# A change to a kernel

A Trainium2 kernel in Tile. Each change is traced through the code before it is run; then its result is given, and at the end why.

## The inputs

From the reference program:

~~~python
D_MODEL = 2048
BATCH = 1
SEQ = 512
DEPTH = 1
DEC_BATCH = 8
DEC_SEQ = 8
PAST_LEN = 2048
PAGE_SIZE = 128
N_BRANCH = 4
BRANCH_W = D_MODEL // 2
A_HD = 64
A_HEADS = BRANCH_W // A_HD
A_DECAY_LORA = 64
A_AAA_LORA = 64
B_HD = 64
B_HEADS = BRANCH_W // B_HD
B_KV_HEADS = B_HEADS // 8
WINDOW = 128
ROPE_THETA = 10000.0
C_HEADS = 8
C_V = BRANCH_W // C_HEADS
C_QK = C_V // 2
C_CONV = 4
D_HEADS = 8
D_QK = BRANCH_W // D_HEADS
D_V = BRANCH_W // D_HEADS
CHUNK = 64
LN_EPS = 1e-5
NEG_INF = -1e30
ALPHA = (2 * DEPTH) ** 0.25
BETA = (8 * DEPTH) ** -0.25
A_COLS = 3 * BRANCH_W + A_DECAY_LORA + A_AAA_LORA
B_COLS = (B_HEADS + 2 * B_KV_HEADS) * B_HD
C_CONV_COLS = 2 * C_HEADS * C_QK
C_COLS = C_CONV_COLS + C_HEADS * C_V + 2 * C_HEADS
D_COLS = D_HEADS * (2 * D_QK + D_V)
MIX_COLS = A_COLS + B_COLS + C_COLS + D_COLS
IN_COLS = MIX_COLS + N_BRANCH * BRANCH_W + N_BRANCH * D_MODEL
kernel_name = 'hybrid_rwkv7_swa_mlstm_retention_step'
_first_inputs = setup_inputs
~~~

The reference program's inputs, by name, type and shape:

~~~text
x_prompt: float32 [1, 512, 2048]
x_sample: float32 [8, 8, 2048]
state_rwkv_S: float32 [1, 8, 16, 64, 64]
state_rwkv_shift: float32 [1, 8, 3200]
cache_swa_k: float32 [1, 8, 128, 2, 64]
cache_swa_v: float32 [1, 8, 128, 2, 64]
state_mlstm_C: float32 [1, 8, 8, 64, 128]
state_mlstm_n: float32 [1, 8, 8, 64]
state_mlstm_m: float32 [1, 8, 8]
state_mlstm_conv: float32 [1, 8, 3, 1024]
state_ret_S: float32 [1, 8, 8, 128, 128]
w_in: float32 [1, 2048, 21904]
a_mu: float32 [1, 3200]
a_w0: float32 [1, 1024]
a_w_up: float32 [1, 64, 1024]
a_a0: float32 [1, 1024]
a_a_up: float32 [1, 64, 1024]
a_k_k: float32 [1, 1024]
a_k_a: float32 [1, 1024]
a_r_k: float32 [1, 16, 64]
a_ln_g: float32 [1, 1024]
a_ln_b: float32 [1, 1024]
b_sinks: float32 [1, 16]
c_conv_w: float32 [1, 4, 1024]
c_conv_b: float32 [1, 1024]
c_i_bias: float32 [1, 8]
c_f_bias: float32 [1, 8]
c_ln_g: float32 [1, 1024]
c_ln_b: float32 [1, 1024]
d_ln_g: float32 [1, 1024]
d_ln_b: float32 [1, 1024]
w_branch: float32 [1, 4, 1024, 2048]
w_out: float32 [1, 2048, 2048]
ln_g: float32 [1, 2048]
ln_b: float32 [1, 2048]
~~~

## The kernel

This version passes the check below. Parts that the changes do not touch are left out, as marked.

~~~python
from contextlib import ExitStack
from types import SimpleNamespace
import numpy as np
import concourse.bass as bass
import concourse.tile as tile
from concourse import mybir
from concourse._compat import with_exitstack
FP32 = mybir.dt.float32
F32R = mybir.dt.float32r
ACTF = mybir.ActivationFunctionType
ALU = mybir.AluOpType
AX = mybir.AxisListType
PSUM = bass.MemoryType.PSUM
NOSYNC = mybir.DependencyInfo(mybir.DependencyClass.NoSync, mybir.DependencyReason.DATA)
DRAM = bass.MemoryType.DRAM
P = 128
D = 2048
SEQ = 512
# ... lines 19 to 36 left out
def _tile_columns():
    cols, at = [], {}
    def add(name, idx):
        at[name] = len(cols)
# ... lines 41 to 58 left out
    for i in range(4):
        for j in range(8):
            blk = perm_b[128 * j:128 * j + 128] if i == 1 else 128 * j + r(128)
            add(f"z{i}_{j}", OFF_Z + 1024 * i + blk)
        for c in range(16):
            add(f"g{i}_{c}", OFF_G + 2048 * i + 128 * c + r(128))
# ... lines 65 to 151 left out
def shift_mix(S, pool, ps, col, out, result):
    V, act, tt, stt = S.V, S.act, S.tt, S.stt
# ... lines 154 to 167 left out
    stt(out[:, 0:SEQ], out[:, 0:SEQ], mu, pa[:, 1:1 + SEQ], ALU.mult, ALU.add)
    stt(os, os, mu, sv[:, :, 1:9], ALU.mult, ALU.add)
    return result
def branch_a(S):
    with S.tc.tile_pool(name="bra", bufs=1) as pool:
# ... lines 173 to 175 left out
        a.ask(1, "kr")
        S.pump(FILL_FIRST)
        a.grams(0)
        for j in range(8):
# ... lines 180 to 182 left out
            if j < 6:
                a.ask(j + 2, "kr")
# ... lines 185 to 187 left out
        S.nc.sync.dma_start(out=S.O["o_shift"], in_=S.oshift)
class RwkvBranch:
    HALF = (slice(0, 64), slice(64, P))
# ... lines 191 to 193 left out
    def __init__(self, S, pool):
        self.S, self.pool = S, pool
# ... lines 196 to 198 left out
        S.shift = pool.tile([P, 25, 8], FP32, name="shift")
        nc.sync.dma_start(out=S.shift, in_=S.I["s_shift"])
        S.oshift = pool.tile([P, 25, 9], FP32, name="oshift")
# ... lines 202 to 213 left out
        for h in range(2):
            r = self.HALF[h]
            S.G.tensor_copy(out=self.Z[r, :, h, self.SLOT_I[h]],
                            in_=S.ident[r, r].unsqueeze(1).to_broadcast([64, 9, 64]))
# ... lines 218 to 228 left out
        S = self.S
# ... lines 230 to 241 left out
    def prepare(self, j):
        S, pool, nc = self.S, self.pool, self.S.nc
        V, G, act, tt, stt, mm, tr, pm = S.V, S.G, S.act, S.tt, S.stt, S.mm, S.tr, S.pm
# ... lines 245 to 248 left out
        V.tensor_scalar(out=kk, in0=k, scalar1=S.par("k_k", j), scalar2=None, op0=ALU.mult)
        act(sq, kk, ACTF.Square)
        S.pump(FILL_SQUARES)
        ps = pm()
# ... lines 253 to 272 left out
        V.tensor_tensor_scan(out=cum, data0=self.rm, data1=s1, initial=0.0, op0=ALU.mult, op1=ALU.add)
# ... lines 274 to 282 left out
        for dst, n, c0, c1 in ((nb, P, 0, 4), (nb4, 64, 4, 5)):
            m = 2 * (c1 - c0)
            V.tensor_copy(out=dst[0:n].rearrange("p (h d) -> p h d", h=m),
                          in_=nr[0:n, 2 * c0:2 * c1].unsqueeze(2).to_broadcast([n, m, 64]))
        S.pump(FILL_NORM)
        for c0, c1 in ((0, 4), (4, 5)):
# ... lines 289 to 292 left out
            ts = slice(0, SEQ) if c0 == 0 else slice(SEQ, T)
# ... lines 294 to 296 left out
        stt(t2, ta, 1.0, kk, ALU.add, ALU.mult)
        tt(kk, kk, s1)
        V.tensor_scalar(out=ta, in0=ta, scalar1=-1.0, scalar2=S.pph[:, 16 + j:17 + j], op0=ALU.add, op1=ALU.mult)
        stt(k, ta, 1.0, k, ALU.add, ALU.mult)
# ... lines 301 to 322 left out
    def invert(self, TT, mu, tu, tmp, m12):
        S, n = self.S, 36 * NG
        act, mm, tr, pm, V = S.act, S.mm, S.tr, S.pm, S.V
        for _ in range(ROWS_BEFORE):
            yield 1
        for i in range(HB - 1):
            a = min(i // NG + 1, NJ)
            w = HB - 1 - i
            S.tt(tmp[0:n, 0:a, 0:w], tu[0:n, 0:a, i:i + 1].to_broadcast([n, a, w]),
                 mu[0:n, i, i + 1:HB].unsqueeze(1).to_broadcast([n, a, w]), eng=S.G)
            S.tt(tu[0:n, 0:a, i + 1:HB], tu[0:n, 0:a, i + 1:HB], tmp[0:n, 0:a, 0:w], ALU.subtract, eng=S.G)
            yield 1
        for _ in range(ROWS_STORE):
            yield 1
        td = S.dpool.tile([36, NJ, NG, HB], FP32, tag="td", name="td", bufs=2)
        S.paced(S.nc.sync.dma_start(out=td.rearrange("c a g t -> g c a t"), in_=tu[0:n]))
        for _ in range(ROWS_LOAD):
# ... lines 340 to 345 left out
        for _ in range(ROWS_AFTER):
            yield 1
        t11, g = self.tile("t11", (9, HB)), self.tile("g12", (9, HB))
        up = (slice(0, HB), slice(64, 64 + HB))
        down = (slice(HB, 64), slice(64 + HB, P))
# ... lines 351 to 358 left out
        for _ in range(ROWS_JOIN):
            yield 1
        ps = [pm() for _ in range(2)]
# ... lines 362 to 364 left out
        two = lambda x: x.rearrange("p c t -> p (c t)")
        act(two(g[down[0]]), ps[0][down[0], 0:9 * HB], scale=-1.0)
        V.tensor_scalar(out=two(g[down[1]]), in0=ps[1][down[1], 0:9 * HB], scalar1=-1.0, scalar2=None, op0=ALU.mult)
        for _ in range(ROWS_JOIN):
            yield 1
        ps = [pm() for _ in range(2)]
# ... lines 371 to 379 left out
        for _ in range(ROWS_JOIN):
            yield 1
    def triangle(self, j):
        S, nc, st = self.S, self.S.nc, self.st[j]
        V, act, tt, mm, pm = S.V, S.act, S.tt, S.mm, S.pm
# ... lines 385 to 387 left out
        for c0, n in ((0, 8), (8, 1)):
            S.pump(FILL_PRODUCTS if c0 == 0 else 1)
            ps = [pm() for _ in range(2)]
# ... lines 391 to 396 left out
            for h in range(2):
                rs = self.HALF[h]
                tt(m1[rs, c0:c0 + n], ps[h][rs, 0:64 * n].rearrange("p (c t) -> p c t", c=n),
                   mk[rs].unsqueeze(1).to_broadcast([64, n, 64]))
# ... lines 401 to 413 left out
        nc.sync.dma_start(out=mu[0:36 * NG].rearrange("p a b -> p (a b)"),
                          in_=m1d.unsqueeze(0).broadcast_to([NG, 36, HB * HB]))
        S.side.append(self.invert(self.TT[j % 2], mu, tu, tmp, m12))
    def grams(self, j):
        S, nc, st = self.S, self.S.nc, self.st[j]
        V, G, act, tt, stt, mm, tr, pm = S.V, S.G, S.act, S.tt, S.stt, S.mm, S.tr, S.pm
# ... lines 420 to 430 left out
        for c0, n in ((0, 4), (4, 4), (8, 1)):
            S.pump(2)
            grams = [pm() for _ in range(2)]
            for c in range(n):
                for h in range(2):
                    rs = self.HALF[h]
                    kr = Z[rs, c0 + c, h, 0::2] if h == 0 else Z[rs, c0 + c, h, 0:2]
                    mm(grams[h][:, c * P:c * P + P], bk[rs, c0 + c].rearrange("p a b -> p (a b)"), kr)
            for h in range(2):
# ... lines 440 to 443 left out
                b1 = lambda x: x.unsqueeze(1).to_broadcast([64, n, 64])
                if n > 1:
                    tt(BN[rs, c0:c0 + n, 1 - self.SLOT_B[h]], pv[rs, :, 1], b1(mk[rs, 2]))
                    dst = Z[ri, c0:c0 + n, h, 0::2] if h == 0 else Z[ri, c0:c0 + n, h, 0:2]
                    tt(dst, pv[ri], mk[ri, 1:3].unsqueeze(1).to_broadcast([64, n, 2, 64]))
# ... lines 449 to 489 left out
    def recur(self, j):
        S, nc, st = self.S, self.S.nc, self.st.pop(j)
        V, G, act, tt, stt, mm, tr, pm = S.V, S.G, S.act, S.tt, S.stt, S.mm, S.tr, S.pm
# ... lines 493 to 496 left out
        e8 = S.eye8.rearrange("p (a b) -> p a b", a=8).unsqueeze(3).to_broadcast([P, 8, 8, 8])
        for s in range(2):
            G.tensor_tensor(out=krm[:, :, s].rearrange("p b (a t) -> p b a t", a=8),
                            in0=st["krs"][:, s].rearrange("p (a t) -> p a t", a=8).unsqueeze(1).to_broadcast([P, 8, 8, 8]),
                            in1=e8, op=ALU.mult)
        yt = self.tile("e0", (9, 64))
        two = lambda x: x.rearrange("p a b -> p (a b)")
# ... lines 504 to 509 left out
        for c in range(8):
# ... lines 511 to 523 left out
            for h in range(2):
                rs, ri = self.HALF[h], self.HALF[1 - h]
                cs = slice(64 * h, 64 * h + 64)
                V.tensor_scalar(out=SV[rs, c + 1, h], in0=py[rs, cs], scalar1=dl[rs, c:c + 1], scalar2=None, op0=ALU.mult)
# ... lines 528 to 542 left out
        mr = S.mrow.unsqueeze(2)
        tt(exp[:, 0], pu[:, 0:64].unsqueeze(1).to_broadcast([P, 8, 64]), mr.to_broadcast([P, 8, 64]))
        for h in range(2):
            ri = self.HALF[1 - h]
            G.tensor_tensor(out=exp[ri, 1], in0=self.Vb[ri, h].unsqueeze(1).to_broadcast([64, 8, 64]),
                            in1=mr[ri].to_broadcast([64, 8, 64]), op=ALU.mult)
# ... lines 549 to 553 left out
        ps = pm()
        mm(ps, self.bbd, exp[:, 0].rearrange("p b v -> p (b v)"), stop=False)
        mm(ps, self.kbd, exp[:, 1].rearrange("p b v -> p (b v)"), start=False)
        so = self.tile("e1")[:, 0:SEQ].rearrange("p (b v) -> p b v", b=8)
        for h in range(2):
            rs = self.HALF[h]
            tt(so[rs], ps[rs].rearrange("p (b v) -> p b v", b=8), S0[rs, :, 64 * h:64 * h + 64], ALU.add)
        tt(so, so, dl[:, 8:16].unsqueeze(2).to_broadcast([P, 8, 64]))
        nc.sync.dma_start(out=S.O["o_rwkv"][j], in_=so)
        bst = self.tile("bst", (9, 6))
        mv = self.tile("bmv", (9, 2))
        for c in range(9):
            V.bn_stats(out=bst[:, c], in_=yt[:, c])
            V.bn_aggr(out=mv[:, c], in_=bst[:, c])
        rs_ = S.rstd(self.pool, mv[:, :, 1], 9)
        tt(yt, yt, mv[:, :, 0:1].to_broadcast([P, 9, 64]), ALU.subtract)
        y = self.tile("e2")
        g, b = S.par("a_g", j), S.par("a_b", j)
        for c0, n in ((0, 4), (4, 4), (8, 1)):
            for h in range(2):
                ri = self.HALF[1 - h]
                tt(self.Yn[ri, 0:n, 64 * h:64 * h + 64], yt[ri, c0:c0 + n],
                   rs_[ri, c0:c0 + n].unsqueeze(2).to_broadcast([64, n, 64]))
            S.pump(FILL_OUT if c0 == 0 else 3)
            ps = pm()
            for c in range(n):
                tr(ps[:, c * P:c * P + P], self.Yn[:, c], S.ident)
            pv = ps[:, 0:n * P].rearrange("p (c s t) -> p c s t", c=n, s=2)
            for h in range(2):
                rs = self.HALF[h]
                act(y[rs, c0 * 64:c0 * 64 + n * 64].rearrange("p (c t) -> p c t", c=n), pv[rs, :, 1 - h], ACTF.Identity,
                    scale=g[rs], bias=b[rs])
        tt(y, y, st["bo"], ALU.add)
        S.finish_y(0, j, y)
def branch_b(S):
    nc, V, mm, tr, act, tt, stt, pm = S.nc, S.V, S.mm, S.tr, S.act, S.tt, S.stt, S.pm
    with S.tc.tile_pool(name="brb", bufs=1) as pool:
        cos, sin = S.const(pool, "cos64"), S.const(pool, "sin64")
        mask = S.const(pool, "bmask")
        mask_s = S.const(pool, "bmask_s").rearrange("p (b k) -> p b k", b=8)
        ck = pool.tile([P, 8, P], FP32, name="ck")
        nc.sync.dma_start(out=ck, in_=S.I["s_ck"])
        cv = pool.tile([P, 8, P], FP32, name="cvc")
        nc.sync.dma_start(out=cv, in_=S.I["s_cv"])
        nc.sync.dma_start(out=S.O["o_ck"], in_=S.I["s_ck2"][:, DS:P])
        nc.sync.dma_start(out=S.O["o_cv"], in_=S.I["s_cv2"][:, DS:P])
        def values(ps):
            vc = pool.tile([P, T], FP32, name="bvc")
            act(S.two(vc), S.flat(ps))
            return vc
        def ask(j):
            if j < 8:
                S.ask(f"b_q{j}", lambda ps: rope(S, pool, ps, cos, sin, 32, "bqr", 3))
        S.ask("b_k", lambda ps: rope(S, pool, ps, cos, sin, 32, "bkr"))
        S.ask("b_v", values)
        ask(0)
        ask(1)
        kr = S.need("b_k")
        nc.sync.dma_start(out=S.O["o_kn"], in_=kr)
        vc = S.need("b_v")
        nc.sync.dma_start(out=S.O["o_vn"], in_=vc)
        vt = pool.tile([P, 4, P], FP32, name="bvt")
        vts = pool.tile([64, P], FP32, name="bvts")
        S.pump(2)
        p1, p2 = pm(), pm()
        for c in range(4):
            tr(p1[:, c * P:c * P + P], vc[:, c * P:c * P + P], S.ident)
        tr(p2[0:64, 0:P], vc[:, SEQ:], S.ident)
        act(vt, p1.rearrange("p (c d) -> p c d", c=4))
        act(vts, p2[0:64, 0:P])
        qs = pool.tile([P, 8, 64], FP32, name="bqs")
        kh, kl = pool.tile([P, SEQ], F32R, name="bkh"), pool.tile([P, SEQ], F32R, name="bkl")
        S.split(kh, kl, kr[:, 0:SEQ])
        def scores(j):
            qr = S.need(f"b_q{j}")
            if j == 0:
                S.pump(12)
            ask(j + 2)
            V.tensor_copy(out=qs[:, j], in_=qr[:, SEQ:])
            qh = pool.tile([P, SEQ], F32R, tag="bqh", name="bqh", bufs=2)
            ql = pool.tile([P, SEQ], F32R, tag="bql", name="bql", bufs=2)
            S.split(qh, ql, qr[:, 0:SEQ])
            sink = S.pp[:, PP["sink"]:PP["sink"] + 16].rearrange("p (e j) -> p e j", e=2)[:, :, j]
            s = pool.tile([P, 4, 2, 256], FP32, tag="bs", name="bs", bufs=2)
# ... lines 638 to 655 stand in the diff
            tt(nm, nm, sk, ALU.max)
            V.tensor_scalar(out=nm, in0=nm, scalar1=-1.0, scalar2=None, op0=ALU.mult)
            den = pool.tile([P, 4, 2], FP32, tag="bden", name="bden", bufs=2)
            sm = pool.tile([P, 4, 2], FP32, tag="bsm", name="bsm", bufs=2)
            for n in range(4):
                for e in range(2):
                    act(s[:, n, e], s[:, n, e], ACTF.Exp, bias=nm[:, n, e:e + 1], accum_out=sm[:, n, e:e + 1])
            tt(den, sk, nm, ALU.add)
            act(den, den, ACTF.Exp)
            tt(den, den, sm, ALU.add)
            V.reciprocal(out=den, in_=den)
            for e in range(2):
                tt(s[:, :, e], s[:, :, e], den[:, :, e:e + 1].to_broadcast([P, 4, 256]), eng=S.G)
            return s
# ... lines 670 to 678 stand in the diff
                    act(pt[:, e, half, n0:4], ps[:, n0 * P:512].rearrange("p (n q) -> p n q", q=P))
            S.pump(4)
            ps = pm()
            for n in range(4):
                for e in range(2):
                    rs = slice(64 * e, 64 * e + 64)
                    cs = slice(n * P, n * P + P)
                    if n:
                        mm(ps[rs, cs], vt[:, n - 1, rs], pt[:, e, 0, n], stop=False)
                    mm(ps[rs, cs], vt[:, n, rs], pt[:, e, 1, n], start=(n == 0))
            y = pool.tile([P, SEQ], FP32, tag="by", name="by", bufs=2)
            act(y, ps)
            nc.sync.dma_start(out=S.yd[1, :, j, 0:SEQ], in_=y)
        before = scores(0)
        S.pump(13)
        for j in range(8):
            after = scores(j + 1) if j < 7 else None
            S.pump(8 if j < 7 else 13)
            outputs(j, before)
            before = after
        s = pool.tile([P, 4, 2, 256], FP32, tag="bs", name="bss", bufs=2).rearrange("p a b c -> p (a b c)")
        s = s[:, 0:8 * 192].rearrange("p (b k) -> p b k", b=8)
        for b in range(8):
            S.pump(1)
            for e in range(2):
                rs = slice(64 * e, 64 * e + 64)
                ps = pm()
                q = pool.tile([P, 8, 8], FP32, tag="bqb", name="bqb", bufs=4)
                V.tensor_copy(out=q[rs], in_=qs[rs, :, b * 8:b * 8 + 8])
                q = q[rs].rearrange("p j t -> p (j t)")
                mm(ps[rs, 0:P], q, ck[rs, b])
                mm(ps[rs, P:192], q, kr[rs, SEQ:])
                stt(s[rs, b], ps[rs, 0:192], 0.125, mask_s[rs, b], ALU.mult, ALU.add)
        nm = pool.tile([P, 8], FP32, name="bnms")
        V.tensor_reduce(out=nm, in_=s, op=ALU.max, axis=AX.X)
        sink = S.par("sink_s")
        V.tensor_scalar(out=nm, in0=nm, scalar1=sink, scalar2=-1.0, op0=ALU.max, op1=ALU.mult)
        den = pool.tile([P, 8], FP32, name="bdens")
        sm = pool.tile([P, 8], FP32, name="bsms")
        for b in range(8):
            act(s[:, b], s[:, b], ACTF.Exp, bias=nm[:, b:b + 1], accum_out=sm[:, b:b + 1])
        act(den, nm, ACTF.Exp, bias=sink)
        tt(den, den, sm, ALU.add)
        V.reciprocal(out=den, in_=den)
        tt(s, s, den.unsqueeze(2).to_broadcast([P, 8, 192]))
        S.pump(16)
        pt = pool.tile([P, 2, 2, 4, P], FP32, tag="bpt", name="bpts", bufs=2).rearrange("p a b c d -> p (a b c) d")[:, 0:8]
        ptn = pool.tile([64, 8, P], FP32, name="bptn")
        for b0 in range(0, 8, 4):
            ps, pn = pm(), pm()
            for b in range(4):
                tr(ps[:, b * P:b * P + P], s[:, b0 + b, 0:P], S.ident)
                tr(pn[0:64, b * P:b * P + P], s[:, b0 + b, P:192], S.ident)
            act(pt[:, b0:b0 + 4], ps.rearrange("p (b q) -> p b q", b=4))
            act(ptn[:, b0:b0 + 4], pn[0:64].rearrange("p (b q) -> p b q", b=4))
        S.pump(2)
        ps = pm()
        for b in range(8):
            for e in range(2):
                rs = slice(64 * e, 64 * e + 64)
                mm(ps[rs, b * 64:b * 64 + 64], cv[:, b, rs], pt[:, b, rs], stop=False)
                mm(ps[rs, b * 64:b * 64 + 64], vts[:, rs], ptn[:, b, rs], start=False)
        ys = pool.tile([P, 8, 8, 8], FP32, name="bys")
        act(ys.rearrange("p j b t -> p b j t"), ps.rearrange("p (b j t) -> p b j t", b=8, j=8))
        nc.sync.dma_start(out=S.yd[1, :, :, SEQ:], in_=ys.rearrange("p j b t -> p j (b t)"))
def gate_rows(S, pool, dpool):
    nc, V, A, act, tt, stt, mm, pm = S.nc, S.V, S.A, S.act, S.tt, S.stt, S.mm, S.pm
    lo = pool.tile([64, T], FP32, tag="glo", name="glo")
    gt = pool.tile([64, T], FP32, tag="ggt", name="ggt")
    def finish(ps):
        act(S.two(lo), S.flat(ps)[64:P])
        tt(S.two(gt), S.flat(ps)[0:64], S.two(lo), ALU.add)
    S.ask("c_g", finish)
    S.need("c_g")
    n = 8
    def row(name):
        return pool.tile([n, T], FP32, tag="g_" + name, name="g_" + name)
    def samp(t):
        return t[:, SEQ:].rearrange("p (b t) -> p b t", b=8)
    li, xf, ab = row("r1"), row("r2"), row("r3")
    act(li, gt[0:8], ACTF.Identity, bias=S.par("gbias", 0, slice(0, 8)))
    act(xf, gt[32:40], ACTF.Identity, bias=S.par("gbias", 1, slice(32, 40)))
# ... lines 761 to 769 left out
    V.tensor_tensor_scan(out=F, data0=rm, data1=lf, initial=0.0, op0=ALU.mult, op1=ALU.add)
# ... lines 771 to 783 left out
    for c in range(4):
        cs = slice(c * P, c * P + P)
# ... lines 786 to 788 left out
    tt(samp(sc), samp(fm), m0.unsqueeze(2).to_broadcast([n, 8, 8]), ALU.add)
    tt(samp(wj), samp(lm), samp(fm)[:, :, 7:8].to_broadcast([n, 8, 8]), ALU.add)
# ... lines 791 to 813 left out
    with S.tc.tile_pool(name="brc0", bufs=1) as pool0:
        with S.tc.tile_pool(name="gates", bufs=1) as gp:
# ... lines 816 to 818 left out
def branch_c_heads(S, fmd, scd, cols):
    nc, V, mm, act, tt, stt, pm = S.nc, S.V, S.mm, S.act, S.tt, S.stt, S.pm
    with S.tc.tile_pool(name="brc", bufs=1, reuse_waits="tile") as pool:
# ... lines 822 to 824 left out
        def conv(j, ps):
# ... lines 826 to 836 left out
            for n in range(4):
                yield
                wn = w[:, n * 8 + j:n * 8 + j + 1]
                if n == 0:
                    V.tensor_scalar(out=c[:, 0:SEQ], in0=e[:, 0:SEQ], scalar1=wn, scalar2=b, op0=ALU.mult, op1=ALU.add)
                    V.tensor_scalar(out=cs, in0=es[:, :, 0:8], scalar1=wn, scalar2=b, op0=ALU.mult, op1=ALU.add)
                else:
                    stt(c[:, 0:SEQ], e[:, n:n + SEQ], wn, c[:, 0:SEQ], ALU.mult, ALU.add)
                    stt(cs, es[:, :, n:n + 8], wn, cs, ALU.mult, ALU.add)
# ... lines 846 to 848 left out
            stt(c, th, 1.0, c, ALU.add, ALU.mult)
            return c
        values = {}
        def ask(j):
            S.ask(f"c_q{j}", lambda ps: conv(j, ps), 256)
            S.ask(f"c_k{j}", lambda ps: conv(4 + j, ps), 256)
            values[j] = [pool.tile([P, T], FP32, tag="vc", name="vc", bufs=4) for _ in range(2)]
# ... lines 856 to 858 left out
        for j in range(4):
# ... lines 860 to 889 left out
            for c in range(5):
                n = P if c < 4 else 64
                src = p1[:, c * P:c * P + P] if c < 4 else p2[0:64, 0:P]
                stt(kt[0:n, c].rearrange("p (e d) -> p e d", e=2), src.rearrange("p (e d) -> p e d", e=2), 0.0625,
                    wj[0:n, c].unsqueeze(2).to_broadcast([n, 2, 64]))
# ... lines 895 to 897 left out
            tt(qm.rearrange("p b (a t) -> p b a t", a=8),
               qd[:, SEQ:].rearrange("p (a t) -> p a t", a=8).unsqueeze(1).to_broadcast([P, 8, 8, 8]),
               eye8.unsqueeze(3).to_broadcast([P, 8, 8, 8]))
            km = pool.tile([64, 8, P], FP32, tag="km", name="km", bufs=1)
            tt(km, kt[0:64, 4].unsqueeze(1).to_broadcast([64, 8, P]), S.mrow[0:64].unsqueeze(2).to_broadcast([64, 8, P]))
# ... lines 903 to 906 left out
            for e in range(2):
                h = 2 * j + e
                rs = slice(64 * e, 64 * e + 64)
                wt = pool.tile([P, 5, P], FP32, tag="wt", name="wt", bufs=2)
                at = pool.tile([P, 5, P], FP32, tag="at", name="at", bufs=2)
                o = pool.tile([P, 5, 129], FP32, tag="o", name="o", bufs=2)
                p1 = pm()
                for c in range(4):
                    cs = slice(c * P, c * P + P)
# ... lines 916 to 926 left out
                for c in range(4):
                    cs = slice(c * P, c * P + P)
# ... lines 929 to 936 left out
                    if c:
                        stt(cn[c][rs], cn[c - 1][rs], scb[rs, c * P + P - 1:c * P + P], pst[rs, 0:129], ALU.mult, ALU.add)
# ... lines 939 to 948 left out
                V.tensor_scalar(out=den, in0=d, scalar1=-1.0, scalar2=None, op0=ALU.mult)
# ... lines 950 to 954 left out
            tt(cn0, cn0, scl.to_broadcast([P, 8, 129]))
            for b0 in range(0, 8, 2):
                pst = pm()
                for b in range(b0, b0 + 2):
                    for e in range(2):
                        rs = slice(64 * e, 64 * e + 64)
# ... lines 961 to 966 left out
def rope(S, pool, ps, cos, sin, half, name, bufs=2):
# ... lines 968 to 980 left out
    S.tt(sw, sw, sin, eng=S.G)
# ... lines 982 to 984 left out
def rope_rows(S, pool, src, cos, sin, half, name):
# ... lines 986 to 992 left out
    for _ in range(LOADED):
# ... lines 994 to 1001 left out
def branch_d(S):
    nc, V, mm, act, tt, stt, pm = S.nc, S.V, S.mm, S.act, S.tt, S.stt, S.pm
    with S.tc.tile_pool(name="brd", bufs=1) as pool:
# ... lines 1005 to 1017 left out
        for h in range(8):
            qr, kr, vc = S.need(f"d_q{h}"), S.need(f"d_k{h}"), vcs.pop(h)
# ... lines 1020 to 1023 left out
            tt(qd[:, 0:SEQ].rearrange("p (c t) -> p c t", c=4), qr[:, 0:SEQ].rearrange("p (c t) -> p c t", c=4),
               dq[:, h].unsqueeze(1).to_broadcast([P, 4, P]))
            tt(qd[:, SEQ:].rearrange("p (c t) -> p c t", c=8), qr[:, SEQ:].rearrange("p (c t) -> p c t", c=8),
               dq[:, h, 0:8].unsqueeze(1).to_broadcast([P, 8, 8]))
            kt = pool.tile([P, 5, P], FP32, tag="kt", name="kt", bufs=2)
            vt = pool.tile([P, 5, P], FP32, tag="vt", name="vt", bufs=2)
            for src, dst, key in ((kr, kt, True), (vc, vt, False)):
# ... lines 1031 to 1042 left out
            at = pool.tile([P, 4, P], FP32, tag="at", name="at", bufs=2)
            p1 = pm()
            for c in range(4):
                cs = slice(c * P, c * P + P)
                mm(p1[:, cs], kr[:, cs], qr[:, cs])
            tt(at, p1.rearrange("p (c t) -> p c t", c=4), ddec[:, h].unsqueeze(1).to_broadcast([P, 4, P]))
            ats = pool.tile([64, 64], FP32, tag="ats", name="ats", bufs=2)
            p2 = pm()
            mm(p2[0:64, 0:64], kr[:, SEQ:], qr[:, SEQ:])
# ... lines 1052 to 1055 left out
            for c in range(4):
                cs = slice(c * P, c * P + P)
# ... lines 1058 to 1065 left out
                if c:
                    stt(new, st, GAM128[h], pst[:, 0:P], ALU.mult, ALU.add)
# ... lines 1068 to 1075 left out
            tt(qm.rearrange("p b (a t) -> p b a t", a=8),
               qd[:, SEQ:].rearrange("p (a t) -> p a t", a=8).unsqueeze(1).to_broadcast([P, 8, 8, 8]),
               eye8.unsqueeze(3).to_broadcast([P, 8, 8, 8]))
# ... lines 1079 to 1084 left out
            tt(km, kt[0:64, 4].unsqueeze(1).to_broadcast([64, 8, P]), S.mrow[0:64].unsqueeze(2).to_broadcast([64, 8, P]))
            for b4 in range(2):
# ... lines 1087 to 1090 left out
                stt(sv, sv, GAM8[h], pst.rearrange("p (b v) -> p b v", b=4), ALU.mult, ALU.add)
            nc.sync.dma_start(out=S.O["o_ret"][h], in_=s0)
            head_out(S, pool, o, 3, h, "d")
def head_out(S, pool, o, i, h, which, den=None):
    nc, V, act, pm = S.nc, S.V, S.act, S.pm
# ... lines 1096 to 1112 left out
    for c in range(5):
        n = P if c < 4 else 64
        V.tensor_scalar(out=o[0:n, c, 0:P], in0=o[0:n, c, 0:P], scalar1=mv[0:n, c, 0:1], scalar2=r[0:n, c:c + 1],
                        op0=ALU.subtract, op1=ALU.mult)
# ... lines 1117 to 1126 left out
def input_forms(S, pool, keep, seven, t1):
    act, tt = S.act, S.tt
    for k in range(8):
        x = pool.tile([P, 2, T], FP32, tag="xs2", name="xs2")
        S.paced(S.nc.sync.dma_start(out=x, in_=S.I["xT"][:, k::8]))
        for _ in range(3):
# ... lines 1133 to 1146 left out
class Seven:
    def __init__(self, S, seven, t1, spool, evpool, jobs):
        self.S, self.seven, self.t1, self.spool, self.ev = S, seven, t1, spool, evpool
        self.units, self.before, self.after, self.ready = [], {}, {}, {}
# ... lines 1151 to 1162 left out
    def form(self, name, k):
        S, f = self.S, self.seven
# ... lines 1165 to 1168 left out
        ts = slice(half * SPL, half * SPL + SPL)
        return S.xh[k][:, ts], S.xl[k][:, ts]
    def first_form(self, q):
        S = self.S
# ... lines 1173 to 1182 left out
        S = self.S
# ... lines 1184 to 1191 left out
    def close(self, s, key, name, parts):
        def f():
            S = self.S
            out = s[key] = S.zpool.tile([P, T], FP32, tag="zs", name="zs", bufs=2)
            for t0, t1, src in parts():
# ... lines 1197 to 1200 left out
                if name[0] == "z":
                    S.stt(out[:, t0:t1], out[:, t0:t1], 1.0, src, ALU.add, ALU.mult)
        return f
    def store(self, s, key, name):
        def f():
# ... lines 1206 to 1208 left out
            else:
                i, j = (int(v) for v in name[1:].split("_"))
# ... lines 1211 to 1214 left out
        S, s, u = self.S, {}, len(self.units)
        at, before, after = self.at, self.before, self.after
# ... lines 1217 to 1220 left out
        def add(u0, out, a, b, op, new=False):
# ... lines 1222 to 1253 left out
        S, s, u = self.S, {}, len(self.units)
        at, before, after = self.at, self.before, self.after
        at(before, u - 5, self.load(s, "A11", name, 0, S.wpool, "raw", 3))
        at(before, u - 4, self.load(s, "A12", name, 1, S.wpool, "raw", 3))
        for src, both in (("A11", (("X", "B11"), ("W", "T1"))), ("A12", (("W", "B22"), ("X", "B21")))):
# ... lines 1259 to 1267 left out
    def split(self, u):
        if 0 <= u < len(self.units):
            s, src, g, _ = self.units[u]
# ... lines 1271 to 1280 left out
        S = self.S
# ... lines 1282 to 1303 left out
def hybrid_kernel(ctx: ExitStack, tc: tile.TileContext, I, O):
    nc = tc.nc
    PE = nc.tensor
# ... lines 1307 to 1339 left out
    def pm(name="pm"):
        return psm.tile([P, 512], FP32, tag="pm", name=name)
    def stt(out, in0, scalar, in1, op0=ALU.mult, op1=ALU.mult):
        V.scalar_tensor_tensor(out=out, in0=in0, scalar=scalar, in1=in1, op0=op0, op1=op1)
    def tt(out, in0, in1, op=ALU.mult, eng=None):
# ... lines 1345 to 1348 left out
        PE.matmul(out=out, lhsT=lhsT, rhs=rhs, start=start, stop=stop)
    ordered = InOrder(PE)
    def mm(out, lhsT, rhs, start=True, stop=True, **k):
        ordered.matmul(out=out, lhsT=lhsT, rhs=rhs, start=start, stop=stop, **k)
# ... lines 1353 to 1356 left out
    def split(hi, lo, src, scale=None):
# ... lines 1358 to 1360 left out
        else:
            act(hi, src, scale=scale)
            stt(lo, src, scale, hi.bitcast(FP32), ALU.mult, ALU.subtract)
    early = {}
    def load_early(name, k0):
        raw = wpool.tile([P, 8, P], FP32, tag="raw", name="raw", bufs=3)
        nc.sync.dma_start(out=raw, in_=I["wi"][AT[name]][:, k0:k0 + 8])
        early[AT[name], k0] = raw
# ... lines 1369 to 1410 left out
        ps = psd.tile([P, 2, 512], FP32, tag="d", name="psd")
# ... lines 1412 to 1422 left out
        for ps in dense_steps(src, nk, hi, lo, spl):
            pass
        return ps
    def gate_steps():
        yield None
        ps = psd.tile([P, 2, 512], FP32, tag="d", name="psd")
        for k0 in range(0, 16, 8):
            raw = wpool.tile([P, 8, P], FP32, tag="raw", name="raw", bufs=3)
            nc.sync.dma_start(out=raw, in_=I["wg"][:, k0:k0 + 8])
            for q in range(0, 8, 4):
# ... lines 1433 to 1437 left out
                for k in range(4):
                    kk = k0 + q + k
# ... lines 1440 to 1476 left out
    def pump(n):
        for _ in range(n):
            finishing[:] = [f for f in finishing if step_finish(*f)]
            if side and next(side[0], None) is None:
                side.pop(0)
            if not current:
                start()
            if not current:
                return
            c = current[0]
            ps = next(c[2])
            c[3] -= 1
            if c[3] == AHEAD and len(current) == 1:
                start()
            if c[3] == 0:
                for _ in c[2]:
                    pass
                current.pop(0)
                end(c[0], c[1], ps)
    def duet():
        jobs = [asked.pop(0) for _ in range(2)]
# ... lines 1498 to 1500 left out
        for both in zip(*steps):
            pass
        for job, ps in zip(jobs, both):
# ... lines 1504 to 1523 left out
    V.tensor_scalar(out=pph[:, 0:16], in0=pp[:, PP["w0"]:PP["w0"] + 16], scalar1=0.5, scalar2=None, op0=ALU.mult)
    V.tensor_scalar(out=pph[:, 16:24], in0=pp[:, PP["k_a"]:PP["k_a"] + 8], scalar1=0.5, scalar2=None, op0=ALU.mult)
    mhalf = p1pool.tile([P, 16], FP32, name="mhalf")
    V.memset(mhalf, -0.5)
    def par(name, j=0, rows=slice(0, P)):
# ... lines 1529 to 1532 left out
    def finish_z(i, j):
        def f(ps):
            zs = zpool.tile([P, T], FP32, tag="zs", name="zs", bufs=2)
            act(two(zs), flat(ps), ACTF.Tanh, scale=0.5)
            stt(two(zs), two(zs), 1.0, flat(ps), ALU.add, ALU.mult)
            for _ in range(STORE):
# ... lines 1539 to 1541 left out
    def finish_g(i, j):
        def f(ps):
            gs = zpool.tile([P, T], FP32, tag="zs", name="zs", bufs=2)
            act(two(gs), flat(ps), ACTF.Tanh, scale=0.5)
            for _ in range(STORE):
# ... lines 1547 to 1550 left out
    def finish_v(n):
        def f(ps):
            vs = zpool.tile([P, T], FP32, tag="zs", name="vs", bufs=2)
            act(two(vs), flat(ps))
            for _ in range(STORE):
# ... lines 1556 to 1559 left out
    work += [(f"z{i}_{j}", finish_z(i, j), SPL) for i in range(4) for j in range(8)]
    work += [(f"g{i}_{c}", finish_g(i, c), SPL) for i in ORDER for c in range(16)]
    def finish_y(i, j, y):
        nc.sync.dma_start(out=yd[i, :, j], in_=y)
    def rstd(pool, var, n, rows=slice(0, P), tag="rstd"):
# ... lines 1565 to 1568 left out
    S = SimpleNamespace(**{k: v for k, v in locals().items() if k != "ctx"})
# ... lines 1570 to 1596 left out
    ys = [([], []) for _ in range(4)]
# ... lines 1598 to 1622 left out
    def finish_wb(n, c):
        def f(pb):
            th = gates.pop((n, c))
            if n == 0:
                stt(two(merged[c]), two(th), 1.0, flat(pb), ALU.add, ALU.mult)
            else:
                stt(two(th), two(th), 1.0, flat(pb), ALU.add, ALU.mult)
                tt(merged[c], merged[c], th, ALU.add)
            if n == 3:
# ... lines 1632 to 1634 left out
                for dst, t0, t1 in ((lo[:, 0:SEQ], 0, SEQ), (h[:, T:], SEQ, T)):
                    stt(dst, merged[c][:, t0:t1], 0.5, h[:, t0:t1].bitcast(FP32), ALU.mult, ALU.subtract)
# ... lines 1637 to 1654 left out
    work = [(f"w{n}_{c}", finish_wb(n, c), SPL) for n in range(4) for c in range(16)]
    branch_steps.update((f"w{n}_{c}", wb_steps(n, c)) for n in range(4) for c in range(16))
# ... lines 1657 to 1675 left out
    for c in range(4):
        cs = slice(c * 512, c * 512 + 512)
        pieces = []
        for k0 in range(0, 16, 2):
            raw = wpool.tile([P, 8, P], FP32, tag="raw", name="raw", bufs=3)
            nc.sync.dma_start(out=raw.rearrange("p (a b) c -> p a (b c)", a=2), in_=I["wo"][c, :, k0:k0 + 2])
            for q in range(2):
                if k0 + q < 12:
                    wh = w3.tile([P, 512], F32R, tag=f"w3h{k0 + q}", name="w3h")
                    wl = w3.tile([P, 512], F32R, tag=f"w3l{k0 + q}", name="w3l")
                elif k0 + q == 12:
# ... lines 1687 to 1703 left out
        for m, (t0, n) in enumerate(toks):
# ... lines 1705 to 1714 left out
            stt(r[:, cs], r[:, cs], ALPHA, ps[0:n], ALU.mult, ALU.add)
# ... lines 1716 to 1724 left out
            rs = p3.tile([P, 2], FP32, tag="rs", name="rs", bufs=2)[0:n]
# ... lines 1726 to 1731 left out
            for i in (3, 0, 1, 2):
                hs = slice(512 * i, 512 * i + 512)
# ... lines 1734 to 1738 left out
                else:
                    stt(r[:, hs], r[:, hs], mv[:, 0:1], g, ALU.subtract, ALU.mult)
                    stt(r[:, hs], r[:, hs], rs[:, 1:2], b, ALU.mult, ALU.add)
# ... lines 1742 to 1772 left out
    for at, c in ((0, gi), (32, gf), (64, gi), (96, gf)):
# ... lines 1774 to 1837 left out
~~~

## The check

Each version is built for the chip and then run in the instruction-level simulator with its race detector on. The run must end, and the outputs must be finite and agree with the reference within bounds. A version can fail by a data race, a semaphore race, a deadlock, NaN or inf, wrong values, a read of memory that it has not written, or a refusal by the build. The simulator fills memory that was never written with NaN and refuses most reads of bytes that still belong to an earlier tile. Tile gives a tile its slot at its first write; tiles of one tag take their slots in the order in which the code first writes them, while other ready work may be reordered; a deadlock over slots is found when the kernel is built.

## Change 1, to the kernel above

~~~diff
--- before.py
+++ after.py
@@ -638,18 +638,20 @@
             V.memset(s[:, 0, :, 0:P], NEG)
             for n in range(4):
                 k0 = 0 if n else P
-                S.pump(1)
+                if n % 2 == 0:
+                    S.pump(2)
+                ps = pm().rearrange("p (e k) -> p e k", e=2)
                 for e in range(2):
                     rs = slice(64 * e, 64 * e + 64)
-                    ps = pm()
                     qc, kc = slice(n * P, n * P + P), slice(n * P - P + k0, n * P + P)
                     if n:
-                        mm(ps[:, 0:256], qh[rs, qc], kh[rs, kc], stop=False)
-                        mm(ps[:, 0:256], qh[rs, qc], kl[rs, kc], start=False, stop=False)
-                        mm(ps[:, 0:256], ql[rs, qc], kh[rs, kc], start=False)
+                        mm(ps[:, e], qh[rs, qc], kh[rs, kc], stop=False)
+                        mm(ps[:, e], qh[rs, qc], kl[rs, kc], start=False, stop=False)
+                        mm(ps[:, e], ql[rs, qc], kh[rs, kc], start=False)
                     else:
-                        mm(ps[:, k0:256], qr[rs, qc], kr[rs, kc])
-                    stt(s[:, n, e, k0:256], ps[:, k0:256], 0.125, mask[:, k0:256], ALU.mult, ALU.add)
+                        mm(ps[:, e, k0:256], qr[rs, qc], kr[rs, kc])
+                stt(s[:, n, :, k0:256], ps[:, :, k0:256], 0.125,
+                    mask[:, k0:256].unsqueeze(1).to_broadcast([P, 2, 256 - k0]), ALU.mult, ALU.add)
             nm = pool.tile([P, 4, 2], FP32, tag="bnm", name="bnm", bufs=2)
             V.tensor_reduce(out=nm, in_=s, op=ALU.max, axis=AX.X)
             sk = sink.unsqueeze(1).to_broadcast([P, 4, 2])
@@ -670,9 +672,9 @@
         def outputs(j, s):
             pt = pool.tile([P, 2, 2, 4, P], FP32, tag="bpt", name="bpt", bufs=2)
             for e in range(2):
+                S.pump(2)
                 for half in range(2):
                     n0 = 1 - half
-                    S.pump(1)
                     ps = pm()
                     for n in range(n0, 4):
                         tr(ps[:, n * P:n * P + P], s[:, n, e, half * P:half * P + P], S.ident)
~~~

### Trace

1. The diff, hunk by hunk.
- Hunk 1a, `scores`: `S.pump(1)` on every n becomes `S.pump(2)` on n = 0 and 2.
- Hunk 1b: `ps = pm()` moves out of the `e` loop. One tile of tag `pm`, [128, 512] fp32, is viewed as [128, 2, 256] and serves both e.
- Hunk 1c: the matmul outputs become `ps[:, e]` and `ps[:, e, k0:256]`. The operands `qh`, `ql`, `kh`, `kl`, `qr`, `kr` keep the slices `rs`, `qc`, `kc`.
- Hunk 1d: two `stt` per n become one, which writes `s[:, n, :, k0:256]`, reads `ps[:, :, k0:256]` and a broadcast `mask`.
- Hunk 2, `outputs`: `S.pump(1)` per half becomes `S.pump(2)` per e.

2. Do the pump counts change? In `scores` the old total is 4 × 1 = 4 and the new one 2 × 2 = 4. In `outputs` the old total is 2 × 2 × 1 = 4 and the new one 2 × 2 = 4. `pump` advances `finishing`, `side` and `current` once per step, so the same background work is traced per call. Each moved pump stands before `ps = pm()` and after the previous reader of `ps` (`stt` in `scores`, `act(pt[...])` in `outputs`). No `pm` tile of this code is open across a pump, and no accumulation group is split by one. The totals agree.

3. Slots of tag `pm`. `scores` took 8 tiles per j and now takes 4. Each is written by matmuls and released after one `stt`. The `bufs` of `psm` is in lines left out. Demand falls, with one tile open at a time in trace order, so no cycle over slots arises here.

4. Geometry of the shared tile. `pm()` returns `psm.tile([P, 512], FP32, ...)`: 512 × 4 = 2048 bytes per partition, exactly one bank. `ps[:, 0]` is bytes 0 to 1023 and `ps[:, 1]` is bytes 1024 to 2047 of that bank.
- n = 0: k0 = 128, `kc` = 0:128, `qc` = 0:128. e = 0 writes columns 128 to 255, e = 1 writes columns 384 to 511.
- n = 1: k0 = 0, `kc` = 0:256, `qc` = 128:256. e = 0 writes columns 0 to 255, e = 1 writes 256 to 511.
- n = 3: `kc` = 256:512, `qc` = 384:512, inside SEQ = 512, with the same columns.
The stationary operand has 128 columns, so each matmul writes all 128 partitions, all four quadrants. Every output stays inside the bank and inside bounds.

5. Does the second group's start spoil the first group's sum? For n = 1 the order is: e = 0 `stop=False` (start true), then `start=False, stop=False`, then `start=False`; after that e = 1 does the same three. The e = 1 start clears the written-bits of the whole bank on four quadrants, but not the data. The Trainium skill, PSUM — Partial Sum Buffer, states that matmuls start and complete in program order. On that reading the e = 0 group has no matmul left when its bits are cleared, and its data stays readable. The e = 1 matmuls with `start=False` add onto columns 256 to 511, whose bits the e = 1 start has just set. The groups are not interleaved, so the written-bits give the right sums.

6. Is the merged `stt` legal, and does it read only written bytes? For n = 0 it reads `ps[:, :, 128:256]`, columns 128 to 255 and 384 to 511, both written in step 4. Columns 0 to 127 and 256 to 383 are neither written nor read. It writes `s[:, 0, :, 128:256]`, and `V.memset(s[:, 0, :, 0:P], NEG)` covers the rest of `s[:, 0]`. For n = 1 to 3 it reads all 512 columns and writes all of `s[:, n]`. The shapes are [128, 2, 128] or [128, 2, 256] on all three operands, since `256 - k0` is 128 or 256. One tensor input is in PSUM and one, `mask`, in SBUF, which respects the limit of one PSUM input on VectorE. `mask` comes from `S.const(pool, "bmask")` before `scores` runs and did not depend on e in the old line either. The scalar 0.125 and both ALU ops are unchanged. Tile orders the `stt` after the TensorE writes of the tile it reads.

7. Neighbours on TensorE: which array rows do the two groups use? `rs = slice(64 * e, 64 * e + 64)` slices both operands. For e = 0, `qr[0:64, qc]` and `kr[0:64, kc]` start at partition 0 with K = 64. For e = 1, `qr[64:128, qc]` and `kr[64:128, kc]` start at partition 64. The Trainium skill, TensorE: Matmul & The Clock Gate, states that the row of the tile position follows the partition where the operands start, and that matmuls in distinct row groups run concurrently. So e = 0 is row tile 0 and e = 1 is row tile 64.

8. What kept the two row tiles apart before, and what does now? Before the change `ps = pm()` stood inside the `e` loop, so each row tile had its own tile and hence its own bank. An `stt` also read each tile separately. After the change, at j = 0, n = 0, `mm(ps[:, 0, 128:256], qr[0:64, ...], kr[0:64, ...])` is directly followed by `mm(ps[:, 1, 128:256], qr[64:128, ...], kr[64:128, ...])`. They write one bank and the same four quadrants. The Trainium skill, PSUM — Partial Sum Buffer, states that different row tiles cannot access one bank at the same time, that software must synchronise them, and that such a pair raises the collision error. Disjoint columns do not help, because the unit is bank × quadrant.

9. Does any printed line put a wait between them? No instruction of another engine stands between the last e = 0 matmul and the first e = 1 matmul; the `stt` now comes after both. Tile gives two TensorE instructions queue order only. `mm` goes through `ordered.matmul`; the body of `InOrder` is left out. The only printed dependency kind is `NOSYNC`, which fixes issue order and carries no semaphore. Program order of start and end, used in step 5, still lets the second matmul begin while the first is writing. The pair recurs for every n and j: at n = 1 to 3 it is `ql[0:64]` × `kh[0:64]` followed by `qh[64:128]` × `kh[64:128]`. That makes 4 × 8 = 32 unsynchronised pairs.

10. Hunk 2, remaining check. For e = 0, half = 0, `n0` = 1 and the transposes fill columns 128 to 511; `act` reads `ps[:, n0 * P:512]`. For half = 1, `n0` = 0 and all 512 columns are written and read. Each half keeps its own `pm()`, and the transposes use all 128 rows. Only the position of the pump differs, which step 2 settled.

11. Weighing. Pumps, slots, bounds, written-bits and the merged `stt` all close. The fault left is in steps 7 to 9: two row tiles write one PSUM bank with no semaphore between them, first at j = 0, n = 0 of `branch_b`, on every schedule. Wrong sums would only follow from that conflict. A refusal at build time for the same pair is possible but ranks lower, as no printed line shows such a check. The forecast is a PSUM bank conflict reported as a data race.

Verdict before the run: it fails with a data race (chance of passing: 14 in 100).

### Result

The version failed with a data race.

~~~text
PsumBankConflict: PSUM bank conflict (core 0): PE WRITE(pm_12504) and the earlier PE WRITE(pm_12504) both use PSUM bank 4, partitions 0-31, and nothing orders them: the earlier instruction is PE instruction #7456 and engine PE is only synchronized with PE instructions through #7389. PSUM collision: two Tensor Engine matmuls from different row tiles (stationary operands at SBUF partitions 0 and 64, tiling mode 64x128) write the same PSUM bank quadrant (partitions 0-127 and 0-127) without ordering. The PE array runs different row tiles of one tiling mode concurrently; on trn2 this is NRT error 1004 (PSUM_COLLISION) at 4 or more fp32 columns per matmul and silently wrong sums at 1-2 columns.
Prior Instruction I-12505 :  PE Matmult wait:S[DVE_49]>=1472 out=[dt.float32@pm_12504_set+128:[[512, 128], [1, 128]]] in=[dt.float32@bkr_12079_set:[[576, 64], [1, 128]], dt.float32@bqr_12344_set:[[576, 64], [1, 128]]] start_tensor_calc=True stop_tensor_calc=True tile_size=(64, 128) tile_position=(0, 0) 
Current Instruction I-12506 :  PE Matmult out=[dt.float32@pm_12504_set+384:[[512, 128], [1, 128]]] in=[dt.float32@bkr_12079_set+36864:[[576, 64], [1, 128]], dt.float32@bqr_12344_set+36864:[[576, 64], [1, 128]]] start_tensor_calc=True stop_tensor_calc=True tile_size=(64, 128) tile_position=(64, 0)  update:S[PE_49]+=20
~~~

## Trying a fix

Steps 7 to 9 found this: I-12505 and I-12506 are the j = 0, n = 0 pair, at tile_position (0, 0) and (64, 0), both writing pm_12504 in bank 4. The repair gives each e its own tile; two n can then share it.

~~~diff
--- before.py
+++ after.py
@@ -637,20 +637,25 @@
             s = pool.tile([P, 4, 2, 256], FP32, tag="bs", name="bs", bufs=2)
             V.memset(s[:, 0, :, 0:P], NEG)
-            for n in range(4):
-                k0 = 0 if n else P
-                if n % 2 == 0:
-                    S.pump(2)
-                ps = pm().rearrange("p (e k) -> p e k", e=2)
+            for n0 in (0, 2):
+                S.pump(2)
                 for e in range(2):
                     rs = slice(64 * e, 64 * e + 64)
-                    qc, kc = slice(n * P, n * P + P), slice(n * P - P + k0, n * P + P)
-                    if n:
-                        mm(ps[:, e], qh[rs, qc], kh[rs, kc], stop=False)
-                        mm(ps[:, e], qh[rs, qc], kl[rs, kc], start=False, stop=False)
-                        mm(ps[:, e], ql[rs, qc], kh[rs, kc], start=False)
+                    ps = pm().rearrange("p (m k) -> p m k", m=2)
+                    for m in range(2):
+                        n = n0 + m
+                        k0 = 0 if n else P
+                        qc, kc = slice(n * P, n * P + P), slice(n * P - P + k0, n * P + P)
+                        if n:
+                            mm(ps[:, m], qh[rs, qc], kh[rs, kc], stop=False)
+                            mm(ps[:, m], qh[rs, qc], kl[rs, kc], start=False, stop=False)
+                            mm(ps[:, m], ql[rs, qc], kh[rs, kc], start=False)
+                        else:
+                            mm(ps[:, m, k0:256], qr[rs, qc], kr[rs, kc])
+                    if n0:
+                        stt(s[:, n0:n0 + 2, e], ps[:, :, 0:256], 0.125,
+                            mask[:, 0:256].unsqueeze(1).to_broadcast([P, 2, 256]), ALU.mult, ALU.add)
                     else:
-                        mm(ps[:, e, k0:256], qr[rs, qc], kr[rs, kc])
-                stt(s[:, n, :, k0:256], ps[:, :, k0:256], 0.125,
-                    mask[:, k0:256].unsqueeze(1).to_broadcast([P, 2, 256 - k0]), ALU.mult, ALU.add)
+                        stt(s[:, 0, e, P:256], ps[:, 0, P:256], 0.125, mask[:, P:256], ALU.mult, ALU.add)
+                        stt(s[:, 1, e], ps[:, 1], 0.125, mask[:, 0:256], ALU.mult, ALU.add)
             nm = pool.tile([P, 4, 2], FP32, tag="bnm", name="bnm", bufs=2)
             V.tensor_reduce(out=nm, in_=s, op=ALU.max, axis=AX.X)
~~~

Every matmul into one tile now has the same e, so one row tile writes its bank, and a reused slot waits for the earlier `stt`. Four tiles and four pump steps per j remain; the `stt` count is six, against eight before the change. The unwritten columns 0 to 127 for n = 0 are not read. New are the strided output over two n and the fp32 and F32R matmuls in one bank; both look harmless. Chance of passing: 90 in 100.

The patched version passed the check.

The run confirms that one tile per e and pair of n clears the conflict, with outputs within bounds; the patched version was not run on a chip. The patch cures the fault and adds no wait of its own. It gives up part of the change: the single `stt` over both e, so six per j stand in place of four. The pump hunks passed only together with it.

## Why change 1 failed

The rule that decides the case is in the Trainium skill, PSUM — Partial Sum Buffer: different row tiles of one tiling mode must not write one bank × quadrant unsynchronised. Before the change a `pm()` per e gave each row tile its own bank here.

A chip would be harmed: the skill page reports error 1004 at 4 or more fp32 columns per matmul, and the n = 0 pair writes 128 in each (not run on a chip).

The trace in hindsight. The forecast was right. Steps 7 and 8 decided it: they set the row tiles and named the n = 0 pair. Step 5 inferred too much: starting and completing in program order does not mean that the last e = 0 matmul has ended when the e = 1 start clears the bits of the bank, since the two row tiles may run concurrently, as step 9 says. Its claim, repeated in step 11, that the written-bits give the right sums therefore held only if the two did not overlap. Step 9 rested on the left-out body of `InOrder`; the message settles it, since it finds nothing that orders the two writes. Its count 4 × 8 = 32 holds by the code, but the message shows one pair. Step 3 rested on the left-out `bufs` of `psm`; the patched version also takes four tiles per j and builds. The build accepted the failing version too, which removes the refusal doubt of step 11. The merged `stt` over both e of step 6 was not run to a checked output; the patched version merges over two n instead, with `mask` broadcast in the same way. No second fault showed.

To carry over. When a change packs matmul outputs that had separate PSUM tiles into one bank, compare the start partitions of their operands. If these fall in different row tiles of one tiling mode and the outputs share a quadrant, disjoint columns and program order do not keep the writes apart.
